# A change to a kernel

A Trainium2 kernel in Tile. Each change is traced through the code before it is run; then its result is given, and at the end why.

## The inputs

From the reference program:

~~~python
D_MODEL = 2048
BATCH = 1
SEQ = 256
DEPTH = 4
N_MIXERS = 3
EPS = 1e-6
A_GROUPS = ((128, 1), (512, 4), (2048, 16))
A_N_GROUPS = 3
A_HEADS_PER_GROUP = 8
A_HEAD_DIM = 128
A_WIDTH = A_HEADS_PER_GROUP * A_HEAD_DIM
A_QKV_COLS = 3 * A_N_GROUPS * A_WIDTH
A_IN_COLS = A_QKV_COLS + A_WIDTH
A_ROT_DIM = A_HEAD_DIM // 4
A_ROPE_THETA = 500000.0
A_BLOCK = 128
B_WIDTH = D_MODEL
B_CONV_WIDTH = 31
B_IN_COLS = 3 * B_WIDTH
C_QK_DIM = 256
C_HEADS = D_MODEL // C_QK_DIM
C_V_DIM = 2 * C_QK_DIM
C_QK_WIDTH = C_HEADS * C_QK_DIM
C_V_WIDTH = C_HEADS * C_V_DIM
C_IN_COLS = 2 * C_QK_WIDTH + 2 * C_V_WIDTH
C_CHUNK = 128
C_ROPE_THETA = 10000.0
N_A = (DEPTH + 2) // 3
N_B = (DEPTH + 1) // 3
N_C = DEPTH // 3
kernel_name = "hybrid_dilated_conv_retention_trunk"
_drawn_inputs = setup_inputs
def setup_inputs(seed: int = 0) -> dict:
    key = jax.random.key(seed)
    ks = jax.random.split(key, 16)
    f32 = jnp.float32
    def dense(k, shape, fan_in):
        return jax.random.normal(k, shape, f32) * (fan_in ** -0.5)
    x = jax.random.normal(ks[0], (BATCH, SEQ, D_MODEL), f32)
    offset = jax.random.randint(ks[1], (BATCH, 1), 0, 4096, dtype=jnp.int32)
    positions = (jnp.arange(SEQ, dtype=jnp.int32)[None, :] + offset).astype(jnp.int32)
    norm_w = 1.0 + 0.02 * jax.random.normal(ks[2], (DEPTH, D_MODEL), f32)
    final_norm_w = 1.0 + 0.02 * jax.random.normal(ks[3], (D_MODEL,), f32)
    a_w_in = dense(ks[4], (N_A, D_MODEL, A_IN_COLS), D_MODEL)
    a_w_out = dense(ks[5], (N_A, A_WIDTH, D_MODEL), A_WIDTH)
    b_w_in = dense(ks[6], (N_B, D_MODEL, B_IN_COLS), D_MODEL)
    b_conv_w = dense(ks[7], (N_B, B_CONV_WIDTH, B_WIDTH), B_CONV_WIDTH)
    b_conv_b = 0.01 * jax.random.normal(ks[8], (N_B, B_WIDTH), f32)
    b_ln_w = 1.0 + 0.02 * jax.random.normal(ks[9], (N_B, B_WIDTH), f32)
    b_ln_b = 0.01 * jax.random.normal(ks[10], (N_B, B_WIDTH), f32)
    b_w_out = dense(ks[11], (N_B, B_WIDTH, D_MODEL), B_WIDTH)
    c_w_in = dense(ks[12], (N_C, D_MODEL, C_IN_COLS), D_MODEL)
    c_w_out = dense(ks[13], (N_C, C_V_WIDTH, D_MODEL), C_V_WIDTH)
    return {"x": x, "positions": positions, "norm_w": norm_w, "final_norm_w": final_norm_w,
            "a_w_in": a_w_in, "a_w_out": a_w_out,
            "b_w_in": b_w_in, "b_conv_w": b_conv_w, "b_conv_b": b_conv_b,
            "b_ln_w": b_ln_w, "b_ln_b": b_ln_b, "b_w_out": b_w_out,
            "c_w_in": c_w_in, "c_w_out": c_w_out}
def setup_inputs(seed=0):
    import zlib
    import numpy as np
    out = dict(_drawn_inputs(seed))
    spreads = {}
    factors = {'final_norm_w': 2.944, 'b_conv_b': 5.45, 'b_ln_w': 5.218, 'b_ln_b': 8.0}
    for name, (base, spread) in spreads.items():
        noise = np.random.default_rng([zlib.crc32(name.encode()), seed]).standard_normal(out[name].shape)
        drawn = base * np.exp(spread * noise) if base else spread * noise
        out[name] = __import__('jax').numpy.asarray(drawn.astype(out[name].dtype))
    for name, factor in factors.items():
        out[name] = (out[name] * factor).astype(out[name].dtype)
    return out
~~~

## The kernel

This version passes the check below. Parts that the changes do not touch are left out, as marked.

~~~python
import math
from collections import deque
from contextlib import ExitStack
import numpy as np
import concourse.bass as bass
from concourse import mybir
from concourse._compat import with_exitstack
F32 = mybir.dt.float32
F32R = mybir.dt.float32r
I32 = mybir.dt.int32
AF = mybir.ActivationFunctionType
OP = mybir.AluOpType
PSUM = bass.MemoryType.PSUM
D = 2048
S = 256
KT = D // 128
EPS = 1e-6
NEG = -1e30
A_GCOLS = 3072
A_QKV = 9216
TAPS = 31
BUD = 4.7
BUD2 = 5.5
LOV = 46
PAD = TAPS - 1
NH_C = 8
TWO_PI = 2.0 * math.pi
PI_LO = 3.1415925
CW1 = 6.28125
CW2 = float(np.float32(math.floor((TWO_PI - CW1) * 2.0 ** 17) / 2.0 ** 17))
CW3 = float(np.float32(TWO_PI - CW1 - CW2))
MAGIC = 12582912.0
class Piece:
    def __init__(self, src, kk, n, mm, after=None, before=None, lo="v", budget=3.0):
        self.src, self.kk, self.n = src, kk, n
        self.mm, self.after, self.before, self.lo, self.budget = mm, after, before, lo, budget
        self.prep = None
@with_exitstack
def tile_hybrid_trunk(ctx: ExitStack, tc, x, positions, norm_w, final_norm_w, a_w_in, a_w_out,
                      b_w_in, b_conv_w, b_conv_b, b_ln_w, b_ln_b, b_w_out, c_w_in, c_w_out,
                      ident_d, mask_d, decay_d, freq_d, out):
    nc = tc.nc
    T, V, A, G = nc.tensor, nc.vector, nc.scalar, nc.gpsimd
    glob = ctx.enter_context(tc.tile_pool(name="glob", bufs=1))
    wpool = ctx.enter_context(tc.tile_pool(name="w", bufs=3))
    psum = ctx.enter_context(tc.tile_pool(name="psum", bufs=1, space=PSUM))
    ctx.enter_context(tc.manual_schedule())
    def ps_acc():
        return psum.tile([128, 512], F32, name="ps_acc", tag="acc", bufs=4)
    def ps_s():
        return psum.tile([128, 512], F32, name="ps_s", tag="s", bufs=2)
    def ps_t():
        return psum.tile([128, 512], F32, name="ps_t", tag="t", bufs=2)
    ident = glob.tile([128, 128], F32, name="ident")
    ones = glob.tile([128, 128], F32, name="ones")
    eps = glob.tile([128, 1], F32, name="eps")
    masks = glob.tile([128, 768], F32, name="masks")
    nw = glob.tile([128, KT, 4], F32, name="nw")
    bw = glob.tile([128, KT, 34], F32, name="bw")
    ropeA = glob.tile([32, 2, S], F32, name="ropeA")
    ropeC = glob.tile([128, 2, S], F32, name="ropeC")
    rstd = glob.tile([128, S], F32, name="rstd")
    rstd_p = glob.tile([128, S], F32, name="rstd_p")
    rcol = glob.tile([128, 2], F32, name="rcol")
    ssq = glob.tile([128, 2, S], F32, name="ssq")
    freq = glob.tile([128, 4], F32, name="freq")
    X = [glob.tile([128, 2, S], F32, name=f"x{i}") for i in range(8)]
    XHL = [glob.tile([128, 2, 2, S], F32R, name=f"xhl{i}") for i in range(8)]
    side, slow, rare = deque(), deque(), deque()
    scope = {}
    def open_scope(name, ntmp=5):
        def f():
            scope["ntmp"] = ntmp
            flush()
            if "stack" in scope:
                scope["stack"].close()
            st = ExitStack()
            scope["stack"] = st
            scope["pool"] = st.enter_context(tc.tile_pool(name=name, bufs=1, reuse_waits="tile"))
        return f
    def lt(shape, dt, tag, bufs=1):
        return scope["pool"].tile(shape, dt, name=tag, tag=tag, bufs=bufs)
    def tmp(shape):
        return lt(shape, F32, "tmp", scope["ntmp"])
    def push(cost, fn, brk=False, front=False):
        (side.appendleft if front else side.append)((cost, fn, brk))
    def pop(budget, avail):
        done = False
        while side and avail > 0 and (side[0][0] <= budget or not done):
            c, fn, brk = side.popleft()
            fn()
            done = True
            budget -= c
            avail -= 1
            if brk:
                break
    def flush():
        while side or slow or rare:
            for q in (slow, rare):
                if q:
                    q.popleft()()
            if side:
                side.popleft()[1]()
    def mm_ws(np_, p, kts, hold, xs, nb=1):
        def f(wh, wl):
            if p == 0:
                hold["ps"] = [ps_acc() for _ in range(nb)]
            last = p == np_ - 1
            kk = len(kts)
            order = [(nt, i) for nt in range(2 * nb) for i in range(kk)]
            if hold.get("kouter") and p == 0:
                order = [(nt, i) for i in range(kk) for nt in range(2 * nb)]
            for nt, i in order:
                xh, xl = xs(kts[i])
                ps = hold["ps"][nt // 2][:, (nt % 2) * S:(nt % 2 + 1) * S]
                w_h = wh[:, i, nt * 128:(nt + 1) * 128]
                w_l = wl[:, i, nt * 128:(nt + 1) * 128]
                st = p == 0 and nt % 2 == 0 and i == 0
                T.matmul(ps, w_h, xh, start=st, stop=False, skip_group_check=True)
                T.matmul(ps, w_h, xl, start=False, stop=False, skip_group_check=True)
                T.matmul(ps, w_l, xh, start=False, stop=last and i == kk - 1, skip_group_check=True)
        return f
    def mm_xs2(np_, p, kts, hold, xs):
        def f(wh, wl):
            if p == 0:
                hold["ps"] = [ps_acc()]
            kk = len(kts)
            for t in range(2):
                for i in range(kk):
                    ps = hold["ps"][0][:, t * 256:(t + 1) * 256]
                    xh, xl = (v[:, t * 128:(t + 1) * 128] for v in xs(kts[i]))
                    T.matmul(ps, xh, wh[:, i, :], start=p == 0 and t == 0 and i == 0, stop=False,
                             skip_group_check=True)
                    T.matmul(ps, xh, wl[:, i, :], start=False, stop=False, skip_group_check=True)
                    T.matmul(ps, xl, wh[:, i, :], start=False, stop=p == np_ - 1 and i == kk - 1,
                             skip_group_check=True)
        return f
    def mm_xs(np_, p, kts, hold, xs):
        def f(wh, wl):
            if p == 0:
                hold["ps"] = [ps_acc(), ps_acc()]
            kk = len(kts)
            order = [(i, t) for i in range(kk) for t in range(2)]
            if p == np_ - 1:
                order = [(i, t) for t in range(2) for i in range(kk)]
            for i, t in order:
                ps = hold["ps"][t]
                xh, xl = (v[:, t * 128:(t + 1) * 128] for v in xs(kts[i]))
                T.matmul(ps, xh, wh[:, i, :], start=p == 0 and i == 0, stop=False)
                T.matmul(ps, xh, wl[:, i, :], start=False, stop=False)
                T.matmul(ps, xl, wh[:, i, :], start=False, stop=p == np_ - 1 and i == kk - 1)
        return f
    def x_of(kt):
        return XHL[kt // 2][:, kt % 2, 0], XHL[kt // 2][:, kt % 2, 1]
    pieces = []
    def wslab(w, kt0, kk, c0, n):
        return w[kt0 * 128:(kt0 + kk) * 128, c0:c0 + n].rearrange("(k p) n -> p k n", p=128)
    def chunk_ws(w, c0, nk, after, xs=x_of, kt0=0, before=None, lo=lambda p: "v", budget=3.0, hold=None,
                 mm=None):
        hold = {} if hold is None else hold
        mm = mm or mm_ws
        np_ = nk // 8
        for p in range(np_):
            kts = list(range(p * 8, p * 8 + 8))
            pieces.append(Piece(wslab(w, kt0 + p * 8, 8, c0, 256), 8, 256, mm(np_, p, kts, hold, xs),
                                after=(lambda: after(hold["ps"][0])) if p == np_ - 1 else None,
                                before=before if p == 0 else None, lo=lo(p), budget=budget))
    def group_ws(w, c0, nk, after, xs, before=None, budget=3.0, lo=lambda p: "v"):
        holds = [{}, {}]
        np_ = nk // 4
        for p in range(np_):
            kts = list(range(p * 4, p * 4 + 4))
            for e in range(2):
                def done(e=e):
                    for b in range(2):
                        after(c0 // 256 + 2 * e + b, holds[e]["ps"][b])
                pieces.append(Piece(wslab(w, p * 4, 4, c0 + e * 512, 512), 4, 512,
                                    mm_ws(np_, p, kts, holds[e], xs, nb=2),
                                    after=done if p == np_ - 1 else None,
                                    before=before if p == 0 and e == 0 else None, lo=lo(p), budget=budget))
    def defer_first(n0, s1, s2, last=1):
        pieces[n0 + last].prep = s1
        def f(after=pieces[n0 + last].after):
            s2()
            after()
        pieces[n0 + last].after = None
        pieces[n0 + last + 1].prep = f
    def chunk_xs(w, c0, nk, after, xs=x_of, before=None, budget=3.0):
        hold = {}
        np_ = nk // 4
        for p in range(np_):
            kts = list(range(p * 4, p * 4 + 4))
            pieces.append(Piece(wslab(w, p * 4, 4, c0, 512), 4, 512, mm_xs(np_, p, kts, hold, xs),
                                after=(lambda: after(hold["ps"])) if p == np_ - 1 else None,
                                before=before if p == 0 else None, budget=budget))
    def row2(r):
        return r[:, None, :].to_broadcast([128, 2, S])
    def v3(ap):
        return ap.rearrange("p (n t) -> p n t", n=2)
    def norm_stats(perm_in, want_perm, want_col):
        def s1():
            ps = ps_t()
            for j in range(2):
                T.matmul(ps[:, 0:S], ones, ssq[:, j], start=j == 0, stop=j == 1)
            dst = rstd_p if perm_in else rstd
            A.activation(dst, ps[:, 0:S], AF.Sqrt, bias=eps)
            V.reciprocal(dst, dst)
            if want_perm and not perm_in:
                V.tensor_copy(rstd_p.rearrange("p (a b m) -> p a b m", a=4, b=4),
                              rstd.rearrange("p (m b a) -> p a b m", b=4, a=4))
        def s2():
            src = rstd_p if want_perm else rstd
            ps = ps_t()
            for t in range(2):
                T.transpose(ps[:, t * 128:(t + 1) * 128], src[:, t * 128:(t + 1) * 128], ident)
            V.tensor_copy(rcol, ps[:, 0:S].rearrange("p (t q) -> p t q", t=2)[:, :, 0])
        return s1, (s2 if want_col else None)
    def accum_ssq(c, sq):
        if c == 0:
            G.tensor_copy(ssq, sq)
        else:
            G.tensor_tensor(ssq, ssq, sq, op=OP.add)
    late = {}
    def new_x(c, ps, layer, perm):
        V.tensor_tensor(X[c], v3(ps), X[c], op=OP.add)
        if layer is None:
            return
        w = [nw[:, 2 * c + j, layer:layer + 1] for j in range(2)]
        hold = {}
        def hi():
            if perm:
                xw = hold["xw"] = tmp([128, 2, S])
                for j in range(2):
                    A.activation(xw[:, j].rearrange("p (a b m) -> p a b m", a=4, b=4),
                                 X[c][:, j].rearrange("p (m b a) -> p a b m", b=4, a=4), AF.Copy, scale=w[j])
                A.activation(XHL[c][:, :, 0], xw, AF.Copy)
            else:
                for j in range(2):
                    A.activation(XHL[c][:, j, 0], X[c][:, j], AF.Copy, scale=w[j])
            hold["sq"] = tmp([128, 2, S])
            A.activation(hold["sq"], X[c], AF.Square)
        def lo():
            if perm:
                V.tensor_tensor(XHL[c][:, :, 1], hold["xw"], XHL[c][:, :, 0].bitcast(F32), op=OP.subtract)
            else:
                for j in range(2):
                    V.scalar_tensor_tensor(XHL[c][:, j, 1], X[c][:, j], w[j], XHL[c][:, j, 0].bitcast(F32),
                                           op0=OP.mult, op1=OP.subtract)
            accum_ssq(c, hold["sq"])
        def both(prev):
            if prev:
                prev()
            hi()
        prev = late.pop("lo", None)
        if c < 7:
            late["lo"] = lo
            slow.append(lambda: both(prev))
        else:
            while slow:
                slow.popleft()()
            both(prev)
            lo()
    def rope_tables(dst, P, pos, f, sgn):
        a = tmp([128, S])[:P]
        n = tmp([128, S])[:P]
        V.tensor_scalar(a, pos, f, None, op0=OP.mult)
        V.tensor_scalar(n, a, 1.0 / TWO_PI, MAGIC, op0=OP.mult, op1=OP.add)
        V.tensor_scalar(n, n, MAGIC, None, op0=OP.subtract)
        for c in (CW1, CW2, CW3):
            V.scalar_tensor_tensor(a, n, -c, a, op0=OP.mult, op1=OP.add)
        V.tensor_scalar(a, a, PI_LO, -PI_LO, op0=OP.min, op1=OP.max)
        A.activation(n, a, AF.Sin, scale=0.5)
        A.activation(dst[:, 1], a, AF.Sin)
        V.tensor_tensor(n, n, n, op=OP.mult)
# ... lines 275 to 277 left out
    def load_pos(perm):
        pi = lt([128, S], I32, "tmp", scope["ntmp"])
        A.dma_start(pi, bass.AP(tensor=positions.tensor, offset=positions.offset, ap=[[0, 128], [1, S]]))
        pf = tmp([128, S])
        if perm:
            V.tensor_copy(pf.rearrange("p (a b m) -> p a b m", a=4, b=4),
                          pi.rearrange("p (m b a) -> p a b m", b=4, a=4))
        else:
            V.tensor_copy(pf, pi)
        return pf
    tc_open = []
    def layer_a(L, wi, wo, first, next_layer, final):
        st = {}
        VT, QK, ZT, OT = {}, {}, {}, {}
        def enter():
            open_scope("start" if first else f"a{L}", 7)()
            if first:
                start()
        def start():
# ... lines 297 to 302 left out
            for c4 in range(4):
                for t in range(2):
                    for a in range(2):
                        src = bass.AP(tensor=x.tensor, offset=x.offset + (2 * t + a) * D + c4 * 512,
                                      ap=[[4 * D, 4], [16 * D, 16], [1, 512]])
                        nc.sync.dma_start(xin[c4][a * 64:(a + 1) * 64, t, :], src)
                if c4 < 3:
                    load(c4)
# ... lines 311 to 316 left out
            B_ = {}
            def prep(c4):
# ... lines 319 to 325 left out
                for c in (2 * c4, 2 * c4 + 1):
# ... lines 327 to 330 left out
                    for j in range(2):
                        w = nw[:, 2 * c + j, L:L + 1]
                        V.scalar_tensor_tensor(XHL[c][:, j, 1], p3[:, j], w, XHL[c][:, j, 0].bitcast(F32),
                                               op0=OP.mult, op1=OP.subtract)
            def keep(c4):
                for c in (2 * c4, 2 * c4 + 1):
                    p3 = v3(B_[c])
                    sq = tmp([128, 2, S])
                    A.activation(sq, B_[c], AF.Square)
                    accum_ssq(c, sq)
                    for j in range(2):
                        V.tensor_copy(X[c][:, j].rearrange("p (m b a) -> p a b m", b=4, a=4),
                                      p3[:, j].rearrange("p (a b m) -> p a b m", a=4, b=4))
# ... lines 344 to 365 left out
        def params():
            pos, par = {}, []
            for h in range(2):
# ... lines 369 to 374 left out
                par.append(t)
            def turn(h):
                ps = ps_t()
                for i in range(8):
                    T.transpose(ps[:, i * 34:(i + 1) * 34], par[h][:, i * 128:(i + 1) * 128], ident[:34, :34])
                V.tensor_copy(bw[:, h * 8:(h + 1) * 8], ps[:, 0:272].rearrange("p (k c) -> p k c", c=34))
# ... lines 381 to 387 left out
        def after_v(g, half):
            def f(ps):
                v = lt([128, 2, 512], F32, "v", 7)
                VT[g, half] = v
                A.activation(v[:, 0], ps[0], AF.Copy, scale=rcol[:, 0:1])
                V.tensor_scalar(v[:, 1], ps[1], rcol[:, 1:2], None, op0=OP.mult)
            return f
        def after_qk(g, w, hp):
            def f(ps):
                q = lt([128, 2, S], F32, "qk", 8)
                QK[g, w, hp] = q
                V.tensor_tensor(q, v3(ps), row2(rstd_p), op=OP.mult)
                sw = tmp([128, 2, S])[:32]
                V.stream_shuffle(sw, q[:32], [(i + 16) % 32 for i in range(32)])
                G.tensor_tensor(q[:32], q[:32], ropeA[:, 0:1].to_broadcast([32, 2, S]), op=OP.mult)
                G.tensor_tensor(sw, sw, ropeA[:, 1:2].to_broadcast([32, 2, S]), op=OP.mult)
                G.tensor_tensor(q[:32], q[:32], sw, op=OP.add)
            return f
        def attention(hp):
            units = [(h, qt) for h in range(2) for qt in range(2)]
            U = {}
            scale = 128.0 ** -0.5
            def scores(u):
# ... lines 411 to 428 left out
                U[u] = p
            def turn(u):
                p = U[u]
                ps = ps_t()
                for b in range(4):
                    T.transpose(ps[:, b * 128:(b + 1) * 128], p[:, b * 128:(b + 1) * 128], ident)
                pt = tmp([128, 512])
                A.activation(pt, ps, AF.Copy)
                U[u] = pt
            def values(u):
# ... lines 439 to 447 left out
                blocks = [(0, 0, g0), (0, 1, g0 + 128), (1, qt, g1), (2, qt, g1 + 128)]
                for n, (g, kt, b) in enumerate(blocks):
                    T.matmul(ps, VT[g, hd // 4][:, kt, cs], pt[:, b:b + 128], start=n == 0, stop=n == 3)
                A.activation(o[:, h, qt * 128:(qt + 1) * 128], ps, AF.Copy)
            for n in range(7):
                def group(n=n):
                    if n >= 3:
                        values(units[n - 3])
                    if 2 <= n < 6:
                        turn(units[n - 2])
                    if n < 4:
                        scores(units[n])
                push(2.9, group, brk=True)
        def after_gate(hp):
            def f(ps):
                g = lt([128, 2, S], F32, "g", 3)
                V.tensor_tensor(g, v3(ps), row2(rstd_p), op=OP.mult)
                def z():
                    A.activation(g, g, AF.Silu)
                    zf = tmp([128, 2, S])
                    for h in range(2):
                        V.tensor_tensor(zf[:, h].rearrange("p (m b a) -> p a b m", b=4, a=4),
                                        OT[hp, "o"][:, h].rearrange("p (a b m) -> p a b m", a=4, b=4),
                                        g[:, h].rearrange("p (a b m) -> p a b m", a=4, b=4), op=OP.mult)
                    z_ = lt([128, 2, 2, S], F32R, "v", 7)
                    ZT[hp] = z_
                    A.activation(z_[:, :, 0], zf, AF.Copy)
                    V.tensor_tensor(z_[:, :, 1], zf, z_[:, :, 0].bitcast(F32), op=OP.subtract)
                push(1.5, z, front=hp < 3)
            return f
        s1, s2 = norm_stats(first, True, True)
        n0 = len(pieces)
        for i, (half, g) in enumerate((h, g) for h in range(2) for g in range(3)):
            chunk_xs(wi, g * A_GCOLS + 2048 + half * 512, KT, after_v(g, half), before=enter if i == 0 else None)
        defer_first(n0, s1, s2, 3)
        def qk(hp):
            for g in range(3):
                for w in range(2):
                    af = after_qk(g, w, hp)
                    if g == 2 and w == 1:
                        def af(ps, af=af):
                            af(ps)
                            attention(hp)
                    chunk_ws(wi, g * A_GCOLS + w * 1024 + hp * 256, KT, af)
        def gate(hp):
            chunk_ws(wi, A_QKV + hp * 256, KT, after_gate(hp), budget=4.6)
        for hp in range(4):
            qk(hp)
        for hp in range(4):
            gate(hp)
        def z_of(kt):
            return ZT[kt // 2][:, kt % 2, 0], ZT[kt // 2][:, kt % 2, 1]
        if not final:
            for c in range(8):
                chunk_ws(wo, c * 256, 8, lambda ps, c=c: new_x(c, ps, next_layer, False), xs=z_of,
                         before=flush if c == 0 else None, hold={"kouter": c == 0})
            return
        fin = {}
        def turn_x(c):
            def f():
                ps = ps_t()
                for j in range(2):
                    for t in range(2):
                        T.transpose(ps[:, (j * 2 + t) * 128:(j * 2 + t + 1) * 128],
                                    X[c][:, j, t * 128:(t + 1) * 128], ident)
                A.activation(X[c], ps, AF.Copy)
            return f
        def prep():
            for c in range(8):
                push(1.5, turn_x(c))
        pieces[n0].prep = prep
        def evict(c, t, ps):
            y = fin["y", c, t] = lt([128, 512], F32, "qk", 8)
            for e in range(2):
                V.tensor_tensor(y[:, e * 256:(e + 1) * 256].rearrange("p (j f) -> p j f", j=2),
                                ps[:, e * 256:(e + 1) * 256].rearrange("p (j f) -> p j f", j=2),
                                X[2 * c + e][:, :, t * 128:(t + 1) * 128], op=OP.add)
            A.activation(tmp([128, 512]), y, AF.Square, accum_out=fin["s"][:, t, c:c + 1])
            if c < 3:
                G.tensor_tensor(y, y, fin["fw", c // 2][:, c % 2], op=OP.mult)
        def finish(t):
            r = lt([128, 2], F32, "yr", 2)
            V.tensor_reduce(r[:, 0:1], fin["s"][:, t], mybir.AxisListType.X, OP.add)
            A.activation(r[:, 1:2], r[:, 0:1], AF.Sqrt, bias=eps, scale=1.0 / D)
            V.reciprocal(r[:, 1:2], r[:, 1:2])
            for c in (0, 2, 1, 3):
# ... lines 534 to 536 left out
                elif c == 0:
                    A.activation(y, y, AF.Copy, scale=r[:, 1:2])
                else:
                    V.tensor_scalar(y, y, r[:, 1:2], None, op0=OP.mult)
                nc.sync.dma_start(out[0, t * 128:(t + 1) * 128, c * 512:(c + 1) * 512], y)
        def after_out(c):
            def f(ps):
                for t in range(2):
                    evict(c, t, ps[t])
                    if c == 3:
                        finish(t)
            return f
        def enter_out():
            flush()
            fin["s"] = lt([128, 2, 4], F32, "ys")
            A.activation(lt([128, 1], F32, "warm"), eps, AF.Sqrt)
            for e in range(2):
                fw = fin["fw", e] = lt([128, 2, 512], F32, "v", 7)
                nc.sync.dma_start(fw, bass.AP(tensor=final_norm_w.tensor, offset=final_norm_w.offset + e * 1024,
                                              ap=[[0, 128], [1, 1024]]))
        for c in range(4):
            chunk_xs(wo, c * 512, 8, after_out(c), xs=z_of, before=enter_out if c == 0 else None)
    def layer_b(L, wi, wo, next_layer):
        CT, GT, ZT = {}, {}, {}
        ln = {}
        HEAD = 4
        def tok(ps, t):
            return ps[:, t * 256:(t + 1) * 256]
        def turn(src, dst):
            ps = ps_acc()
            for j in range(2):
                for t in range(2):
                    T.transpose(ps[:, j * S + t * 128:j * S + (t + 1) * 128], src[:, t, j * 128:(j + 1) * 128], ident)
            A.activation(dst, v3(ps), AF.Copy)
        def after_glu(c):
            def f(ps):
                sg = lt([128, 2, 256], F32, "sg", 2)
                for t in range(2):
                    A.activation(sg[:, t], tok(ps, t), AF.Sigmoid, scale=rcol[:, t:t + 1])
                ln["sg", c] = sg
            return f
        def after_val(c):
            def f(ps):
                sg = ln.pop(("sg", c))
                def m_():
                    for t in range(2):
                        V.scalar_tensor_tensor(sg[:, t], tok(ps, t), rcol[:, t:t + 1], sg[:, t],
                                               op0=OP.mult, op1=OP.mult)
                def t_():
                    u = lt([128, 2, PAD + S], F32, "u", 4)
                    G.memset(u[:, :, 0:PAD], 0.0)
                    turn(sg, u[:, :, PAD:])
                    conv(c, u)
                if c == 0:
                    m_()
                else:
                    slow.append(m_)
                slow.append(t_)
            return f
        def conv(c, u):
            ct = lt([128, 2, S], F32, "big", 19)
            CT[c] = ct
            st = {}
            def taps(k):
                def f():
                    if k == 0:
                        st["ps"] = [(ps_t if c % 2 else ps_s)() for _ in range(2)]
                    acc = [b[:, 0:S] for b in st["ps"]]
                    for j in range(2):
                        w = bw[:, 2 * c + j, k:k + 1]
                        src = u[:, j, k:k + S]
                        if k == 0:
                            A.activation(acc[j], src, AF.Identity, bias=bw[:, 2 * c + j, 31:32], scale=w)
                        else:
                            V.scalar_tensor_tensor(ct[:, j] if k == TAPS - 1 else acc[j], src, w, acc[j],
                                                   op0=OP.mult, op1=OP.add)
                return f
            for k in range(TAPS):
                push(0.78 if k else 0.1, taps(k))
                if k == 16 and c > 0:
                    push(0.0, lambda: rare.append(lambda: moments(c - 1)))
            if c == 7:
                layernorm()
        def add_to(key, src):
            if key in ln:
                G.tensor_tensor(ln[key], ln[key], src, op=OP.add)
            else:
                ln[key] = lt([128, 2, S], F32, key)
                G.tensor_copy(ln[key], src)
        D = {}
        def sq1(c, eng=None):
            D[c] = tmp([128, 2, S])
            (eng or G).tensor_tensor(D[c], CT[c], row2(ln["shift"]), op=OP.subtract)
        def sq2(c):
            A.activation(D[c], D[c], AF.Square)
        def sq3(c):
            add_to("lsq", D.pop(c))
        def moments(c):
            add_to("lsum", CT[c])
            if c == HEAD - 1:
                def mean():
                    ps = ln["ps"] = ps_acc()
                    for j in range(2):
                        T.matmul(ps[:, 0:S], ones, ln["lsum"][:, j], start=j == 0, stop=j == 1)
                def keep():
                    ln["shift"] = lt([128, S], F32, "shift")
                    A.activation(ln["shift"], ln["ps"][:, 0:S], AF.Copy, scale=8.0 / HEAD)
                rare.append(mean)
                rare.append(keep)
                for k in range(HEAD + 2):
                    def stage(k=k):
                        if k >= 2:
                            sq3(k - 2)
                        if 1 <= k <= HEAD:
                            sq2(k - 1)
                        if k < HEAD:
                            sq1(k)
                    rare.append(stage)
            elif c >= HEAD:
                for fn in (sq1, sq2, sq3):
                    rare.append(lambda fn=fn: fn(c))
        def layernorm():
            def st1():
                while rare:
                    rare.popleft()()
                sq1(7, V)
                sq2(7)
            def st2():
                for key, last in (("lsum", CT[7]), ("lsq", D[7])):
                    ps = ln["p" + key] = ps_acc()
                    for n, src in enumerate((ln[key][:, 0], ln[key][:, 1], last[:, 0], last[:, 1])):
                        T.matmul(ps[:, 0:S], ones, src, start=n == 0, stop=n == 3)
            def st3():
                mu = ln["mu"] = lt([128, S], F32, "mu")
                A.activation(mu, ln["plsum"][:, 0:S], AF.Copy)
                d = tmp([128, S])
                V.tensor_tensor(d, mu, ln["shift"], op=OP.subtract)
                V.tensor_tensor(d, d, d, op=OP.mult)
                r = ln["r"] = lt([128, S], F32, "lr")
                V.tensor_tensor(r, ln["plsq"][:, 0:S], d, op=OP.subtract)
                V.tensor_scalar(r, r, 0.0, None, op0=OP.max)
                A.activation(r, r, AF.Sqrt, bias=eps)
                V.reciprocal(r, r)
            push(1.0, st1, brk=True)
            push(1.0, st2, brk=True)
            push(2.0, st3, brk=True)
            def n1(c):
                (V if c < 2 else G).tensor_tensor(CT[c], CT[c], row2(ln["mu"]), op=OP.subtract)
                V.tensor_tensor(CT[c], CT[c], row2(ln["r"]), op=OP.mult)
            def n2(c):
                for j in range(2):
                    kt = 2 * c + j
                    A.activation(CT[c][:, j], CT[c][:, j], AF.Silu, bias=bw[:, kt, 33:34],
                                 scale=bw[:, kt, 32:33])
            def n3(c):
                V.tensor_tensor(CT[c], CT[c], GT[c], op=OP.mult)
                zh, zl = (lt([128, 2, S], F32R, "big", 19) for _ in range(2))
                ZT[c] = (zh, zl)
                A.activation(zh, CT[c], AF.Copy)
            def n4(c):
                zh, zl = ZT[c]
                V.tensor_tensor(zl, CT[c], zh.bitcast(F32), op=OP.subtract)
            def group(n):
                def f():
                    if n >= 2:
                        n4(n - 2)
                    if 1 <= n < 9:
                        n3(n - 1)
                    if n < 8:
                        n1(n)
                        n2(n)
                    if n >= 2:
                        ln["z"] = n - 2
                return f
            for n in range(10):
                push(2.0, group(n))
        def after_gate(c):
            def f(ps):
                sg = lt([128, 2, 256], F32, "sg", 2)
                for t in range(2):
                    A.activation(sg[:, t], tok(ps, t), AF.Silu, scale=rcol[:, t:t + 1])
                def t_():
                    GT[c] = lt([128, 2, S], F32, "big", 19)
                    turn(sg, GT[c])
                slow.append(t_)
            return f
        s1, s2 = norm_stats(False, False, True)
        n0 = len(pieces)
        def lo(p):
            return "g" if 6 <= len(pieces) - n0 < LOV else "v"
        for c in range(8):
            chunk_ws(wi, 2048 + c * 256, KT, after_glu(c), before=open_scope(f"b{L}") if c == 0 else None,
                     lo=lo, budget=BUD, mm=mm_xs2)
            chunk_ws(wi, c * 256, KT, after_val(c), lo=lo, budget=BUD, mm=mm_xs2)
        defer_first(n0, s1, s2)
        for c in range(8):
            chunk_ws(wi, 4096 + c * 256, KT, after_gate(c), lo=lo, budget=BUD2, mm=mm_xs2)
        def z_of(kt):
            return ZT[kt // 2][0][:, kt % 2], ZT[kt // 2][1][:, kt % 2]
        def ready():
            while slow:
                slow.popleft()()
            while ln.get("z", -1) < 1:
                side.popleft()[1]()
        for g in range(2):
            group_ws(wo, g * 1024, KT, lambda c, ps: new_x(c, ps, next_layer, False), z_of,
                     before=ready if g == 0 else None, budget=5.0)
    def layer_c(L, wi, wo, next_layer):
        st, ZT = {}, {}
        def enter():
            open_scope(f"c{L}")()
            st["rope"] = lt([128, 2, S], F32, "rope")
        def fold():
            for i in range(2):
                V.tensor_tensor(st["rope"][:, i], ropeC[:, i], rstd, op=OP.mult)
        def after_qk(h, w):
            def f(ps):
                o = lt([128, 2, S], F32, "qk", 3)
                st[w, h] = o
                m1 = tmp([128, 2, S])
                m2 = tmp([128, 2, S])
                V.tensor_tensor(m1, v3(ps), st["rope"][:, 0:1].to_broadcast([128, 2, S]), op=OP.mult)
                V.tensor_tensor(m2, v3(ps), st["rope"][:, 1:2].to_broadcast([128, 2, S]), op=OP.mult)
                V.tensor_tensor(o[:, 0], m1[:, 0], m2[:, 1], op=OP.subtract)
                V.tensor_tensor(o[:, 1], m1[:, 1], m2[:, 0], op=OP.add)
                if w == 0:
                    dc = lt([128, 384], F32, "dec", 2)
                    A.dma_start(dc, decay_d[h])
                    st["d", h] = dc
            return f
        def split(x, shape, tag):
            hi, lo = lt(shape, F32R, tag + "h"), lt(shape, F32R, tag + "l")
            A.activation(hi, x, AF.Copy)
            V.tensor_tensor(lo, x, hi.bitcast(F32), op=OP.subtract)
            return hi, lo
        def after_v(h):
            def f(ps):
                v = lt([128, 2, 512], F32, "v")
                m = lt([128, 4], F32, "vm", 2)
                for t in range(2):
                    A.activation(v[:, t], ps[t], AF.Copy, scale=rcol[:, t:t + 1], accum_out=m[:, t:t + 1])
                V.tensor_scalar(m[:, 2:4], m[:, 0:2], 1.0 / 512, None, op0=OP.mult)
                for t in range(2):
                    V.tensor_scalar(v[:, t], v[:, t], m[:, 2 + t:3 + t], None, op0=OP.subtract)
                st["v", h] = v
                retention(h)
            return f
        def after_gate(h):
            def f(ps):
                g = st["g", h] = lt([128, 2, 512], F32, "g")
                for t in range(2):
                    A.activation(g[:, t], ps[t], AF.Silu, scale=rcol[:, t:t + 1])
                if h == 7:
                    gated(h)
            return f
        def retention(h):
            def r0():
                st["vs", h] = split(st.pop(("v", h)), [128, 2, 512], "v")
            def r1():
                q, k = st.pop((0, h)), st.pop((1, h))
                ps = ps_s()
                for d in range(2):
                    T.matmul(ps[:, 0:256], k[:, d, 0:128], q[:, d, :], start=d == 0, stop=d == 1,
                             skip_group_check=True)
                for d in range(2):
                    T.matmul(ps[:, 256:384], k[:, d, 128:256], q[:, d, 128:256], start=False, stop=d == 1,
                             skip_group_check=True)
                s_ = lt([128, 384], F32, "s")
                V.tensor_tensor(s_, ps[:, 0:384], st.pop(("d", h)), op=OP.mult)
                st["s", h] = split(s_, [128, 384], "s")
            def r2():
                (vh, vl), (sh, sl) = st.pop(("vs", h)), st.pop(("s", h))
                o = st["o", h] = [ps_t(), ps_t()]
                for t in range(2):
                    for j in range(t + 1):
                        c = j * 256 + (t - j) * 128
                        for n, (a, b) in enumerate(((sh, vh), (sh, vl), (sl, vh))):
                            T.matmul(o[t], a[:, c:c + 128], b[:, j], start=j == 0 and n == 0,
                                     stop=j == t and n == 2)
                r = st["r", h] = lt([128, 4], F32, "ro", 2)
                for t in range(2):
                    A.activation(tmp([128, 512]), o[t], AF.Square, accum_out=r[:, t:t + 1])
                A.activation(r[:, 2:4], r[:, 0:2], AF.Sqrt, bias=eps, scale=1.0 / 512)
                V.reciprocal(r[:, 2:4], r[:, 2:4])
            push(1.3, r0)
            push(2.5, r1, brk=True)
            push(2.9, r2, brk=True)
            if h < 7:
                gated(h)
        def gated(h):
            def r3():
                g, o, r = st["g", h], st.pop(("o", h)), st.pop(("r", h))
                for t in range(2):
                    V.scalar_tensor_tensor(g[:, t], o[t], r[:, 2 + t:3 + t], g[:, t], op0=OP.mult, op1=OP.mult)
            def r4():
                g = st.pop(("g", h))
                for half in range(2):
                    ps = ps_s()
                    for j in range(2):
                        for t in range(2):
                            c = half * 256 + j * 128
                            T.transpose(ps[:, j * S + t * 128:j * S + (t + 1) * 128], g[:, t, c:c + 128], ident)
                    z_ = ZT[2 * h + half] = lt([128, 2, 2, S], F32R, "z", 6)
                    A.activation(z_[:, :, 0], v3(ps), AF.Copy)
                    V.tensor_tensor(z_[:, :, 1], v3(ps), z_[:, :, 0].bitcast(F32), op=OP.subtract)
            push(2.5, r3, brk=True)
            push(2.5, r4, brk=True)
        s1, s2 = norm_stats(False, False, True)
        def head(h, before):
            chunk_ws(wi, h * 256, KT, after_qk(h, 0), before=before)
            chunk_ws(wi, 2048 + h * 256, KT, after_qk(h, 1))
            parts = [lambda: chunk_xs(wi, 8192 + h * 512, KT, after_gate(h)),
                     lambda: chunk_xs(wi, 4096 + h * 512, KT, after_v(h))]
            for f in parts if h < 7 else parts[::-1]:
                f()
        def outp(p):
            def z_of(kt):
                z = ZT[4 * p + kt // 2]
                return z[:, kt % 2, 0], z[:, kt % 2, 1]
            need = 4 * p + 3
            for c in range(8):
                nl = next_layer if p == 3 else None
                chunk_ws(wo, c * 256, 8, lambda ps, c=c, nl=nl: new_x(c, ps, nl, True), xs=z_of, kt0=8 * p,
                         before=(lambda: ensure(need)) if c == 0 else None, hold={"kouter": c == 0 and p == 3})
        def ensure(i):
            while i not in ZT:
                side.popleft()[1]()
# ... lines 864 to 874 left out
    N = len(pieces)
    raw, split = {}, {}
    def load(i):
        if i < N:
            p = pieces[i]
            raw[i] = wpool.tile([128, p.kk, p.n], F32, name="raw", tag="raw", bufs=3)
            nc.sync.dma_start(raw[i], p.src)
    def cut(i, parts=1):
        if i < N:
            p = pieces[i]
            wh = wpool.tile([128, p.kk, p.n], F32R, name="wh", tag="wh", bufs=3)
            wl = wpool.tile([128, p.kk, p.n], F32R, name="wl", tag="wl", bufs=3)
# ... lines 887 to 894 left out
    for i in range(N):
# ... lines 896 to 905 left out
        if p.prep:
            p.prep()
        avail, waiting = len(side), (len(slow), len(rare))
        if p.after:
            p.after()
        pop(p.budget, avail)
        for q, n in zip((slow, rare), waiting):
            if n and q:
                q.popleft()()
    flush()
    scope["stack"].close()
_INS = ["x", "positions", "norm_w", "final_norm_w", "a_w_in", "a_w_out", "b_w_in", "b_conv_w", "b_conv_b",
# ... lines 918 to 921 left out
    tok = (idx % 16) * 16 + ((idx // 16) % 4) * 4 + idx // 64
    dist = tok[:, None] - tok[None, :]
    def band(window, dil):
        return (dist >= 0) & (dist <= window) & (dist % dil == 0)
# ... lines 926 to 938 left out
    def inv(rot, theta):
        e = -np.arange(0, rot, 2, dtype=np.float32) / np.float32(rot)
        return np.power(theta, e.astype(np.float64)).astype(np.float32)
# ... lines 942 to 948 left out
def kernel(**inputs):
# ... lines 950 to 954 left out
    for name, a in [(n, inputs[n]) for n in _INS] + list(_constants().items()):
        a = np.ascontiguousarray(a)
        arrays[f"in_{name}_dram"] = a
        args.append(nc.dram_tensor(f"in_{name}_dram", a.shape, mybir.dt.from_np(a.dtype), kind="ExternalInput").ap())
    args.append(nc.dram_tensor("out_0_dram", (1, S, D), F32, kind="ExternalOutput").ap())
# ... lines 960 to 964 left out
~~~

## The check

Each version is built for the chip and then run in the instruction-level simulator with its race detector on. The run must end, and the outputs must be finite and agree with the reference within bounds. A version can fail by a data race, a semaphore race, a deadlock, NaN or inf, wrong values, a read of memory that it has not written, or a refusal by the build. The simulator fills memory that was never written with NaN and refuses most reads of bytes that still belong to an earlier tile. Tile gives a tile its slot at its first write; tiles of one tag take their slots in the order in which the code first writes them, while other ready work may be reordered; a deadlock over slots is found when the kernel is built.

## Change 1, to the kernel above

~~~diff
--- before.py
+++ after.py
@@ -22,6 +22,7 @@
 BUD = 4.7
 BUD2 = 5.5
 LOV = 46
+NARROW = 4
 PAD = TAPS - 1
 NH_C = 8
 TWO_PI = 2.0 * math.pi
@@ -185,14 +186,14 @@
             after()
         pieces[n0 + last].after = None
         pieces[n0 + last + 1].prep = f
-    def chunk_xs(w, c0, nk, after, xs=x_of, before=None, budget=3.0):
+    def chunk_xs(w, c0, nk, after, xs=x_of, before=None, lo=lambda p: "v", budget=3.0):
         hold = {}
         np_ = nk // 4
         for p in range(np_):
             kts = list(range(p * 4, p * 4 + 4))
             pieces.append(Piece(wslab(w, p * 4, 4, c0, 512), 4, 512, mm_xs(np_, p, kts, hold, xs),
                                 after=(lambda: after(hold["ps"])) if p == np_ - 1 else None,
-                                before=before if p == 0 else None, budget=budget))
+                                before=before if p == 0 else None, lo=lo(p), budget=budget))
     def row2(r):
         return r[:, None, :].to_broadcast([128, 2, S])
     def v3(ap):
@@ -561,40 +562,41 @@
         ln = {}
         HEAD = 4
         def tok(ps, t):
-            return ps[:, t * 256:(t + 1) * 256]
+            return ps[t] if isinstance(ps, list) else ps[:, t * 256:(t + 1) * 256]
         def turn(src, dst):
             ps = ps_acc()
             for j in range(2):
                 for t in range(2):
                     T.transpose(ps[:, j * S + t * 128:j * S + (t + 1) * 128], src[:, t, j * 128:(j + 1) * 128], ident)
             A.activation(dst, v3(ps), AF.Copy)
-        def after_glu(c):
+        def after_glu(c, n):
             def f(ps):
-                sg = lt([128, 2, 256], F32, "sg", 2)
+                sg = lt([128, 2, 512], F32, "sg", 2)[:, :, :256 * n]
                 for t in range(2):
                     A.activation(sg[:, t], tok(ps, t), AF.Sigmoid, scale=rcol[:, t:t + 1])
                 ln["sg", c] = sg
             return f
-        def after_val(c):
+        def after_val(c, n):
             def f(ps):
                 sg = ln.pop(("sg", c))
                 def m_():
                     for t in range(2):
                         V.scalar_tensor_tensor(sg[:, t], tok(ps, t), rcol[:, t:t + 1], sg[:, t],
                                                op0=OP.mult, op1=OP.mult)
-                def t_():
-                    u = lt([128, 2, PAD + S], F32, "u", 4)
+                def t_(e):
+                    u = lt([128, 2, PAD + S], F32, "u", 5)
                     G.memset(u[:, :, 0:PAD], 0.0)
-                    turn(sg, u[:, :, PAD:])
-                    conv(c, u)
+                    turn(sg[:, :, e * 256:(e + 1) * 256], u[:, :, PAD:])
+                    conv(c + e, u)
                 if c == 0:
                     m_()
                 else:
                     slow.append(m_)
-                slow.append(t_)
+                for e in range(n):
+                    slow.append(lambda e=e: t_(e))
             return f
         def conv(c, u):
-            ct = lt([128, 2, S], F32, "big", 19)
+            ct = lt([128, 2, S], F32, "big", 18)
             CT[c] = ct
             st = {}
             def taps(k):
@@ -690,7 +692,7 @@
                                  scale=bw[:, kt, 32:33])
             def n3(c):
                 V.tensor_tensor(CT[c], CT[c], GT[c], op=OP.mult)
-                zh, zl = (lt([128, 2, S], F32R, "big", 19) for _ in range(2))
+                zh, zl = (lt([128, 2, S], F32R, "big", 18) for _ in range(2))
                 ZT[c] = (zh, zl)
                 A.activation(zh, CT[c], AF.Copy)
             def n4(c):
@@ -712,25 +714,29 @@
                 push(2.0, group(n))
         def after_gate(c):
             def f(ps):
-                sg = lt([128, 2, 256], F32, "sg", 2)
-                for t in range(2):
-                    A.activation(sg[:, t], tok(ps, t), AF.Silu, scale=rcol[:, t:t + 1])
-                def t_():
-                    GT[c] = lt([128, 2, S], F32, "big", 19)
-                    turn(sg, GT[c])
-                slow.append(t_)
+                sg = lt([128, 2, 512], F32, "sg", 2)
+                for t in range(2):
+                    A.activation(sg[:, t], ps[t], AF.Silu, scale=rcol[:, t:t + 1])
+                def t_(e):
+                    GT[c + e] = lt([128, 2, S], F32, "big", 18)
+                    turn(sg[:, :, e * 256:(e + 1) * 256], GT[c + e])
+                for e in range(2):
+                    slow.append(lambda e=e: t_(e))
             return f
         s1, s2 = norm_stats(False, False, True)
         n0 = len(pieces)
         def lo(p):
             return "g" if 6 <= len(pieces) - n0 < LOV else "v"
-        for c in range(8):
-            chunk_ws(wi, 2048 + c * 256, KT, after_glu(c), before=open_scope(f"b{L}") if c == 0 else None,
+        for c in range(NARROW):
+            chunk_ws(wi, 2048 + c * 256, KT, after_glu(c, 1), before=open_scope(f"b{L}") if c == 0 else None,
                      lo=lo, budget=BUD, mm=mm_xs2)
-            chunk_ws(wi, c * 256, KT, after_val(c), lo=lo, budget=BUD, mm=mm_xs2)
+            chunk_ws(wi, c * 256, KT, after_val(c, 1), lo=lo, budget=BUD, mm=mm_xs2)
         defer_first(n0, s1, s2)
-        for c in range(8):
-            chunk_ws(wi, 4096 + c * 256, KT, after_gate(c), lo=lo, budget=BUD2, mm=mm_xs2)
+        for c in range(NARROW, 8, 2):
+            chunk_xs(wi, 2048 + c * 256, KT, after_glu(c, 2), lo=lo, budget=BUD)
+            chunk_xs(wi, c * 256, KT, after_val(c, 2), lo=lo, budget=BUD)
+        for c in range(0, 8, 2):
+            chunk_xs(wi, 4096 + c * 256, KT, after_gate(c), lo=lo, budget=BUD2)
         def z_of(kt):
             return ZT[kt // 2][0][:, kt % 2], ZT[kt // 2][1][:, kt % 2]
         def ready():
~~~

### Trace

**1. The hunks, in order.**
- `NARROW = 4` is a constant.
- `chunk_xs` gains `lo`, passed into `Piece`. It touches the path `cut` takes for a [128,4,512] slab.
- `tok` takes a list of two banks or one tile.
- `after_glu` / `after_val`: tag "sg" grows to [128,2,512], 2 bufs. "u" goes 4 to 5. There are one or two `t_(e)` per chunk, each with a `ps_acc` turn.
- `conv`, `n3`: "big" goes 19 to 18.
- `after_gate`: two banks, 512 columns, two turns into "big".
- Piece list: c 0..3 narrow, then wide pairs (4,5), (6,7), then four wide gates. Each wide chunk opens two of the four "acc" banks.

**2. Indices and shapes.** Narrow: `chunk_ws` passes `hold["ps"][0]`, so `tok` slices 256 columns, and `sg[:, t]` is 256 wide after `[:, :, :256 * n]`. Wide: `mm_xs` gives `ps[t]` of [128 tokens, 512], scaled by `rcol[:, t:t + 1]`, into a 512-wide `sg[:, t]`. For e=1, columns 256..511 of the slab at `c * 256` are chunk c+1, and `conv(c + e, u)` or `GT[c + e]` agrees. The turn reads only `sg` bytes that were written. Values are right.

**3. PSUM flags and `defer_first`.** `mm_xs` sets start at `p == 0 and i == 0` once per bank, and its two groups lie in different banks, so neither start clears the other. `defer_first` touches pieces 1 and 2, both present when it is called. It moves the first sigmoid after `s2` writes `rcol`. Closed.

**4. `lo`.** `lo(p)` is evaluated before each append, so piece numbers 6..45 get "g". The body of `cut` is left out, so nothing is concluded for a [4,512] slab on that path. The raw, wh and wl tiles stay 8192 B each.

**5. SBUF bytes.**
- glob: ident 512, ones 512, masks 3072, nw 256, bw 2176, ropes 4096, rstd pair 2048, ssq 2048, X 16384, XHL 32768, small ones 96: 63968.
- wpool: 9 × 8192 = 73728.
- Scope B: sg 8192, u 5 × 2304 = 11520, big 36864, tmp 10240, lsum and lsq 4096, shift, mu and lr 3072: 73984.
- Total 211680, against 224 KiB less 16 KiB = 212992, which the Trainium skill's SBUF page gives as approximately usable. It fits by about 1,200 bytes on the printed tiles.

**6. "big" at 18.** CT and GT fill 16. In `group(1)`, `n3(0)` finishes with GT[0] and writes zh0. In `group(2)`, zl0 is written, giving 8 CT + 7 GT + 2 = 17. Then CT[0] ends. Later groups hold no more than this. Closed.

**7. Piece timeline.** Layer B numbers its pieces from 0: narrow 0..15, glu(4) 16..19, val(4) 20..23, glu(6) 24..27, val(6) 28..31, gates at 32, 36, 40, 44, four pieces each. `t_` for conv 0 runs at piece 4. At budget 4.7 and 0.78 a tap, 6 taps go per piece from 5. The total is 6(k-4), so at piece 24 it is 120 and at 25 the last four of conv 3 end at 124. Conv 4 is pushed by the slow pop at 25, conv 5 at 26. Pieces 26..31 take 36 taps. Conv 6 and conv 7 are pushed at 33 and 34.

**8. "u" slots.** At piece 34 the live tiles are u5 (26 or fewer taps left), u6 and u7, three of five. At 26 there are two. Closed.

**9. "acc" in the wide val/glu part.** At 24, val(4) holds two banks and glu(6) opens two: four. `m_` runs in the slow pop of 24 and frees two. The turns at 25 and 26 take one each. `mean` comes near piece 30, when only val(6) holds two: three. Closed.

**10. The gate tail.** Budget 5.5 gives 7 taps per piece from 32: the counts after 25 run 43, 50, 57, 64, 71, 78, 85, 92, 99, 106, 113, 120 at piece 43. Piece 44 does the last four, reaching 124 (convs 4..7), leaving 5.5 - 3.12 = 2.38. It then pops `st1` (1.0, `brk=True`). Piece 45 pops `st2` and breaks. Piece 46 pops `st3`.

Slow queue: gate(0) ends at 35, turns at 36 and 37; gate(2) turns at 40 and 41; gate(4) ends at 43, turns at 44 and 45. The queue is empty at each `after`, so the `waiting` test delays each first turn by one piece.

**11. Banks at piece 45.** Gate(6) began at 44 with `hold["ps"] = [ps_acc(), ps_acc()]`: two banks, last read by the Silu activations at 47. `st2` does `ps = ln["p" + key] = ps_acc()` twice: four banks. The slow pop of the same piece then runs `turn(sg[:, :, e * 256:(e + 1) * 256], GT[c + e])` for GT[5], whose `ps = ps_acc()` is a fifth bank of a tag with `bufs=4`.

**12. Can one of the four be freed first?**
- Gate(6)'s banks need the matmuls of 46 and 47, behind the turn's transposes on TensorE. The Trainium skill's TensorE page says matmuls start and complete in program order.
- plsum is freed by `A.activation(mu, ln["plsum"][:, 0:S], AF.Copy)` in `st3`, behind the turn's `A.activation(dst, v3(ps), AF.Copy)` on ScalarE. That copy waits for the transposes, which wait for a bank.
- plsq is freed by the `V.tensor_tensor(r, ...)` that reads `d`, made from mu.

All three ways lead back to the turn. With one-bank gates the count here would be 1 + 2 + 1 = 4, which fits.

**13. What could undo it.** Moving the mu copy ahead of the turn's copy on ScalarE would break the cycle. The kernel opens `tc.manual_schedule()`, which points to written order. The left-out lines 896 to 905 could also shift the count.

**14. Remaining tail.** Piece 47 runs groups 0 and 1, with GT[0] present. `ready` at 48 drains the last turns and reaches z=1. Piece 48 then pops groups 4 and 5 before piece 50 reads ZT[2] and ZT[3]. No missing key or unwritten zl is found.

**15. Weighing.** Values, shapes and printed SBUF space close. The fifth "acc" bank between `st2` and `st3` forms a cycle in written order and would be met at build time. The forecast is a deadlock over PSUM slots. The remaining doubt is reordering on ScalarE.

Verdict before the run: it deadlocks (chance of passing: 24 in 100).

### Result

The version deadlocked.

~~~text
DeadlockException: Deadlock detected!
Tile ps_acc_7770 (needed by I-7771, InstMatmult from kernel.py::570) is waiting for a slot of tag 'acc' of pool 'psum' (bufs=4); all of that tag's slots are held by ps_acc_7672, ps_acc_7673, ps_acc_7759, ps_acc_7764.
Tile raw_7804 (needed by I-7805, InstDMACopy from kernel.py::887) is waiting for a slot of tag 'raw' (without tag= or offset=, a tile's tag is its name) of pool 'w' (bufs=3); all of that tag's slots are held by raw_7651, raw_7702, raw_7757.
If the tiles on a line above must be live at the same time, raise bufs= for their tag or give some of them another tag.
  line 966, in kernel: with _tile.TileContext(nc) as tc:
~~~

## Trying a fix

Steps 11 and 12 found it: `ps_acc_7672` and `ps_acc_7673` are gate(6)'s pair, `ps_acc_7759` and `ps_acc_7764` the sums of `st2`, and `ps_acc_7770` the turn at line 570. The sums need banks outside `acc`; conv 6 has finished with both `s` banks.

~~~diff
--- before.py
+++ after.py
@@ -666,5 +666,5 @@
             def st2():
                 for key, last in (("lsum", CT[7]), ("lsq", D[7])):
-                    ps = ln["p" + key] = ps_acc()
+                    ps = ln["p" + key] = ps_s()
                     for n, src in enumerate((ln[key][:, 0], ln[key][:, 1], last[:, 0], last[:, 1])):
                         T.matmul(ps[:, 0:S], ones, src, start=n == 0, stop=n == 3)
~~~

With the two sums in `s`, piece 45 holds gate(6)'s two `acc` banks plus one turn, three of four. Both `s` banks are free once conv 6's last taps end, which precede `st2` in the queue, and `st3` frees them before layer C asks for `s`. `start=n == 0` clears each bank's bits. The stationary weight path in left-out lines, the narrow SBUF margin and the tail of `big` remain as risks, but their counts close. Chance of passing: 87 in 100.

The patched version passed the check.

The run confirms that the fifth `acc` request was the only fault the check met; the patched version was not run on a chip. The patch cures it and gives up no overlap, since both sums already need conv 6's output. "The sums need banks outside `acc`" is too strong: two 256-column sums fit one bank, giving 2 + 1 + 1 = 4. "Their counts close" cannot cover the left-out weight path, and "stationary" is the wrong word for it in the chunks that changed: `T.matmul(ps, xh, wh[:, i, :], ...)` in `mm_xs` keeps the activations stationary and moves the weights. `mean` and `keep` share the split but fit.

## Why change 1 failed

The deciding rule comes from the code and the result: a request for a fifth slot of four cannot be met when every release must wait, by its data or by the order of its engine's queue, for the work that makes the request. Before the change, the gates held one bank each, and their turns came one at a time, none of them between `st2` and `st3`. The wide gate's second bank and the turn that now comes between `st2` and `st3` make it five, although `st2`, `st3` and the body of `turn` were left as they were.

On a chip. The build stops while the instructions are being ordered, so no program exists and nothing reaches a chip.

The trace in hindsight. The forecast before the run was right. Step 11 decided it, with step 12 closing each way out; both hold. The message settles step 13's doubt about reordering: the ScalarE escape did not occur. The piece numbers still rest on the partly unseen main loop and are not printed by the runs. Step 9's `mean` bank, counted as a third, was no fault. The pass of the patched version also bears out, as far as the check reaches, step 5's conclusion that the tiles fit and step 14's tail. It does not print the byte total.

To carry over. When a chunk changes from one PSUM bank to two, recount every holder of that tag at each piece, including deferred turns and statistics whose banks are opened in one queued step and read in a later one, and check whether each release has to wait, by data or by queue order, for the new request.
